# A change to a kernel

A Trainium2 kernel in Tile for eight cores. Each change is traced through the code before it is run; then its result is given, and at the end why.

## The inputs

From the reference program:

~~~python
D_MODEL = 1024
BATCH = 1
SEQ = 512
DEPTH = 2
SB_HEADS = 4
SB_HEAD_DIM = 64
Q_BLOCK = 128
RET_HEADS = 4
RET_QK_DIM = 64
RET_V_DIM = 128
RET_CHUNK = 128
ROPE_BASE = 10000.0
POOL_GROUPS = 4
POOL_GROUP_DIM = 64
POOL_WINDOWS = (2, 4, 8, 16)
N_BRANCHES = 3
D_FF = 2816
EPS = 1e-6
SB_W = SB_HEADS * SB_HEAD_DIM
RET_QK_W = RET_HEADS * RET_QK_DIM
RET_V_W = RET_HEADS * RET_V_DIM
POOL_W = POOL_GROUPS * POOL_GROUP_DIM
SPLITS = (SB_W, SB_W, SB_W, RET_QK_W, RET_QK_W, RET_V_W, RET_V_W, POOL_W, N_BRANCHES * D_MODEL)
D_IN = SB_W * 3 + RET_QK_W * 2 + RET_V_W * 2 + POOL_W + N_BRANCHES * D_MODEL
kernel_name = "hybrid_sb_retention_pool_macaron"
_drawn_inputs = setup_float32
def setup_float32(seed: int = 0) -> dict:
    key = jax.random.key(0)
    ks = jax.random.split(key, 20)
    def w(k, shape, fan_in):
        return jax.random.normal(k, shape, jnp.float32) * (fan_in ** -0.5)
    def gain(k, shape):
        return 1.0 + 0.02 * jax.random.normal(k, shape, jnp.float32)
    return {
        "x": jax.random.normal(ks[0], (BATCH, SEQ, D_MODEL), jnp.float32),
        "g_ffn1": gain(ks[1], (DEPTH, D_MODEL)),
        "w1_ffn1": w(ks[2], (DEPTH, D_MODEL, D_FF), D_MODEL),
        "w3_ffn1": w(ks[3], (DEPTH, D_MODEL, D_FF), D_MODEL),
        "w2_ffn1": w(ks[4], (DEPTH, D_FF, D_MODEL), D_FF),
        "g_mix": gain(ks[5], (DEPTH, D_MODEL)),
        "w_in": w(ks[6], (DEPTH, D_MODEL, D_IN), D_MODEL),
        "w_branch_sb": w(ks[7], (DEPTH, SB_W, D_MODEL), SB_W),
        "w_branch_ret": w(ks[8], (DEPTH, RET_V_W, D_MODEL), RET_V_W),
        "w_branch_pool": w(ks[9], (DEPTH, POOL_W, D_MODEL), POOL_W),
        "w_pool": w(ks[10], (DEPTH, POOL_GROUPS, POOL_GROUP_DIM, POOL_GROUP_DIM), POOL_GROUP_DIM),
        "pool_scale": gain(ks[11], (DEPTH, POOL_W)),
        "w_out": w(ks[12], (DEPTH, D_MODEL, D_MODEL), D_MODEL),
        "g_ffn2": gain(ks[13], (DEPTH, D_MODEL)),
        "w1_ffn2": w(ks[14], (DEPTH, D_MODEL, D_FF), D_MODEL),
        "w3_ffn2": w(ks[15], (DEPTH, D_MODEL, D_FF), D_MODEL),
        "w2_ffn2": w(ks[16], (DEPTH, D_FF, D_MODEL), D_FF),
        "g_final": gain(ks[17], (D_MODEL,)),
    }
def setup_float32(seed=0):
    import zlib
    import numpy as np
    out = dict(_drawn_inputs(seed))
    spreads = {}
    factors = {'g_ffn1': 4.123, 'pool_scale': 20.561, 'g_ffn2': 30.424, 'g_final': 23.808, 'g_mix': 3.659}
    for name, (base, spread) in spreads.items():
        noise = np.random.default_rng([zlib.crc32(name.encode()), seed]).standard_normal(out[name].shape)
        drawn = base * np.exp(spread * noise) if base else spread * noise
        out[name] = __import__('jax').numpy.asarray(drawn.astype(out[name].dtype))
    for name, factor in factors.items():
        out[name] = (out[name] * factor).astype(out[name].dtype)
    return out
def setup_inputs():
    return {k: jnp.asarray(v).astype(jnp.bfloat16) for k, v in setup_float32(0).items()}
~~~

## The kernel

This version passes the check below. Lines that stand in the diff are not repeated here, as marked.

~~~python
import numpy as np
import ml_dtypes
import concourse.bass as bass
from concourse import mybir
BF = mybir.dt.bfloat16
F32 = mybir.dt.float32
AF = mybir.ActivationFunctionType
OP = mybir.AluOpType
GROUPS = [list(range(8))]
MESH = ("core_a", "core_b", "hbm")
D = 1024
S = 512
L = 2
NC = 2
CH = S // NC
OT = CH // 8
NB = CH // 128
FF = 352
FT = [(0, 128), (128, 128), (256, 96)]
EPS = 1e-6
def input_shard_spec():
    return {
        "w1_ffn1": (None, None, MESH), "w3_ffn1": (None, None, MESH), "w2_ffn1": (None, MESH, None),
        "w1_ffn2": (None, None, MESH), "w3_ffn2": (None, None, MESH), "w2_ffn2": (None, MESH, None),
        "w_branch_sb": (None, None, MESH), "w_branch_ret": (None, None, MESH), "w_branch_pool": (None, None, MESH),
        "w_out": (None, MESH, None),
    }
def tables():
    half = 32
    inv = 10000.0 ** (-np.arange(half) / half)
    pos = np.arange(S)
    ang = pos[:, None] * inv[None, :]
    cos = np.concatenate([np.cos(ang), np.cos(ang)], 1).T
    sin = np.concatenate([np.sin(ang), np.sin(ang)], 1).T
    kt = np.zeros((4, 128, 2, S), np.float32)
    qt = np.zeros((8, 128, 2, NC, 128), np.float32)
    for h in range(4):
        lg = np.log(1.0 - 2.0 ** (-5.0 - h))
        dec = np.exp(pos * lg)
        kt[h, :64, 0] = 1.0
        kt[h, 64:, 0] = cos / dec / 8.0
        kt[h, 64:, 1] = sin / dec / 8.0
        for p in range(2):
            for c in range(NC):
                t = c * CH + p * 128 + np.arange(128)
                qt[2 * h + p, :64, 0, c] = 0.125
                qt[2 * h + p, 64:, 0, c] = cos[:, t] * dec[t]
                qt[2 * h + p, 64:, 1, c] = sin[:, t] * dec[t]
    msk = np.zeros((2, 128, 4, 128), np.float32)
    pool = np.zeros((8, 128, 5, 128), np.float32)
    kk, qq = np.arange(128)[:, None], np.arange(128)[None, :]
    for p in range(2):
        for j in range(2):
            dq = p * 128 + qq - (j * 128 + kk)
            msk[p, :, j] = np.where(dq > 0, 0.0, -1e30)
            msk[p, :, 2 + j] = np.where(dq >= 0, 1.0, 0.0)
        for g, win in enumerate((2, 4, 8, 16)):
            for i, (c, blk) in enumerate([(0, 0), (0, 1), (1, 1), (1, 2), (1, 3)]):
                t = c * CH + p * 128 + qq
                s = blk * 128 + kk
                cnt = np.minimum(t + 1, win)
                pool[2 * g + p, :, i] = np.where((s <= t) & (s > t - win), 1.0 / cnt, 0.0) - (s == t)
    swap = np.zeros((128, 128), np.float32)
    for i in range(32):
        swap[96 + i, 64 + i] = -1.0
        swap[64 + i, 96 + i] = 1.0
# ... lines 67 to 113 stand in the diff
        nc.vector.memset(nones[:], -1.0)
        epsb = wp.tile([128, 2], F32, name="epsb")
        nc.vector.memset(epsb[:, 0:1], EPS)
# ... lines 117 to 122 stand in the diff
                e = out
                while len(e.shape) > 2:
                    e = e[:, 0]
                nc.vector.memset(e[0:1, 0:1], 0.0)
            dma(out=out, in_=in_)
        paced = [False]
        def ffn_tiles(l, f):
            W[l][f"f{f}"] = (wp.tile([128, 8, FF], BF, name=f"w1_{l}{f}"), wp.tile([128, 8, FF], BF, name=f"w3_{l}{f}"),
                             wp.tile([128, 3, D], BF, name=f"w2_{l}{f}"))
        def load_ffn(l, f):
            w1, w3, w2 = W[l][f"f{f}"]
            for k0 in (0, 4):
                for t, n in ((w1, "w1"), (w3, "w3")):
                    src = ins[f"{n}_ffn{f}"][l].rearrange("(k p) n -> p k n", p=128)
                    yield 1.2, adma(out=t[:, k0:k0 + 4, :], in_=src[:, k0:k0 + 4, :])
            src = ins[f"w2_ffn{f}"][l]
            for k in range(2):
                yield 0.73, adma(out=w2[:, k, :], in_=src[k * 128:(k + 1) * 128, :])
            yield 0.73, adma(out=w2[0:96, 2, :], in_=src[256:352, :])
        def mix_tiles(l):
            t = (wp.tile([128, 8, 128], BF, name=f"wk{l}"), wp.tile([128, 8, 256], BF, name=f"wv{l}"),
                 wp.tile([128, 8, 256], BF, name=f"wq{l}"), wp.tile([128, 3, 8, 128], BF, name=f"wg{l}"),
                 wp.tile([128, 12, 128], BF, name=f"wb{l}"), wp.tile([128, D], BF, name=f"wo{l}"),
                 wp.tile([128, 128], BF, name=f"wpl{l}"), wp.tile([128, 1], F32, name=f"psc{l}"))
            wb, wpl = t[4], t[6]
            nc.gpsimd.memset(wb[64:128, 0:4, :], 0.0)
            nc.gpsimd.memset(wb[0:64, 8:12, :], 0.0)
            nc.gpsimd.memset(wpl[:], 0.0)
            W[l]["mix"] = t
        def load_mix(l):
            wk, wv, wq, wg, wb, wo, wpl, psc = W[l]["mix"]
            w = ins["w_in"][l].rearrange("(k p) n -> p k n", p=128)
            yield 0.73, adma(out=wk[:, :, 0:64], in_=w[:, :, bass.ds(256 + hh * 64, 64)])
            yield 0.73, adma(out=wk[:, :, 64:128], in_=w[:, :, bass.ds(1024 + hh * 64, 64)])
            yield 0.73, adma(out=wq[:, :, 0:64], in_=w[:, :, bass.ds(hh * 64, 64)])
            yield 0.73, adma(out=wq[:, :, 64:128], in_=w[:, :, bass.ds(768 + hh * 64, 64)])
            yield 1.46, adma(out=wq[:, :, 128:256], in_=w[:, :, bass.ds(1792 + hh * 128, 128)])
            yield 0.73, adma(out=wv[:, :, 0:64], in_=w[:, :, bass.ds(512 + hh * 64, 64)])
            yield 0.73, adma(out=wv[:, :, 64:128], in_=w[:, :, bass.ds(2304 + hh * 64, 64)])
            yield 1.46, adma(out=wv[:, :, 128:256], in_=w[:, :, bass.ds(1280 + hh * 128, 128)])
            if l == 0:
                yield 0.73, adma(out=ktab[:].rearrange("p a b -> p (a b)"), in_=kt_d[bass.ds(hh, 1)].rearrange("o p f -> (o p) f"))
                yield 0.5, adma(out=qtab[:].rearrange("p a b c -> p (a b c)"), in_=qt_d[bass.ds(pid, 1)].rearrange("o p f -> (o p) f"))
                yield 0.9, adma(out=mp[:].rearrange("p a b -> p (a b)"), in_=mp_d[bass.ds(pid, 1)].rearrange("o p f -> (o p) f"))
            yield 0.1, adma(out=wpl[64:128, 64:128], in_=ins["w_pool"][l, bass.ds(hh, 1)].rearrange("o c e -> (o c) e"))
            pscb = wp.tile([128, 1], BF, name=f"pscb{l}")
            yield 0.1, adma(out=pscb[64:128, :], in_=ins["pool_scale"][l, bass.ds(hh * 64, 64)].rearrange("(p o) -> p o", o=1))
            nc.gpsimd.tensor_copy(psc[64:128, :], pscb[64:128, :])
            for b in range(3):
                yield 1.46, adma(out=wg[:, b], in_=w[:, :, bass.ds(2560 + b * D + pid * 128, 128)])
            yield 0.4, adma(out=wb[0:64, 0:4, :], in_=ins["w_branch_sb"][l].rearrange("(h p) n -> p h n", p=64))
            yield 0.73, adma(out=wb[:, 4:8, :], in_=ins["w_branch_ret"][l].rearrange("(h p) n -> p h n", p=128))
            yield 0.4, adma(out=wb[64:128, 8:12, :], in_=ins["w_branch_pool"][l].rearrange("(h p) n -> p h n", p=64))
# ... lines 176 to 182 stand in the diff
            ffn_tiles(l, 2)
        ktab = wp.tile([128, 2, S], F32, name="ktab")
# ... lines 185 to 205 stand in the diff
            s = next(sems)
            inc = cc.remote_dma_broadcast_einops(dst, src, remote_sem=s, **kw)
            cc.wait_inc(s, inc, acquire=[dst])
        clock = [0.0]
        def mm(o, lhs, rhs, start, stop):
            n = 1
            for d in rhs.shape[1:]:
                n *= d
            clock[0] += max(0.03, n / 1950.0 + 0.003)
# ... lines 215 to 235 stand in the diff
                yield 0.1, LIGHT
        def norm_send(c, gi):
            x = xT[c]
            sq = sp.tile([128, 8, OT], BF, name=f"sq{c}", bufs=1)
            nc.scalar.activation(sq[:], x[:], AF.Square)
# ... lines 241 to 247 stand in the diff
            nc.scalar.activation(lg[:], ss[:, 0:OT], AF.Ln, scale=1.0 / D, bias=eps1)
            rs = sp.tile([128, OT], F32, name="rs")
            nc.scalar.activation(rs[:], lg[:], AF.Exp, scale=-0.5)
            hs = sp.tile([128, 8, OT], BF, name=f"hs{c}", bufs=1)
# ... lines 252 to 266 stand in the diff
                    mm(rv[:, k, b * 16:b * 16 + 16], rcv[c][b][:, k * 128:(k + 1) * 128], sel, True, True)
            nc.vector.tensor_tensor(xT[c][:], xT[c][:], rv, OP.add)
            yield from norm_send(c, gi)
        def sigmoid(e, src):
            nc.scalar.activation(e, src, AF.Exp, scale=-1.0)
            nc.scalar.activation(e, e, AF.Ln, bias=one1[:e.shape[0]])
            nc.scalar.activation(e, e, AF.Exp, scale=-1.0)
        def send_partial(c, b, lhs, w, ks):
            snd = sp.tile([128, D], BF, name="snd", bufs=2)
            yps = [ps.tile([128, 512], F32, name="yp", tag="mm", bufs=4) for n in range(2)]
            for part in ((range(ks - 1), [ks - 1]) if ks > 1 else ([0],)):
                for n in range(2):
                    for i in part:
                        mm(yps[n][:], lhs[i], w[i][:, n * 512:(n + 1) * 512], i == 0, i == ks - 1)
            nc.scalar.activation(snd[:, 0:512], yps[0][:], AF.Copy)
            nc.vector.tensor_copy(snd[:, 512:1024], yps[1][:])
            bcast(rcv[c][b][:], snd[:], rearrange="R (S t) f -> S (R t) f", sizes={"t": 16})
        def own_order(t):
            return t.rearrange("p (r b t) -> p r b t", b=NB, t=16)
        def by_block(t):
            return t.rearrange("p b (r t) -> p r b t", t=16)
        def ffn(l, f, c):
# ... lines 289 to 294 stand in the diff
            for j, (o, m) in enumerate(FT):
                ab = ps.tile([128, 2, CH], F32, name="ab", tag="mm", bufs=4)
                a = sp.tile([128, CH], F32, name=f"a{c}")
# ... lines 298 to 317 stand in the diff
            h = hT[c]
            hc = sp.tile([128, 8, NB, 128], BF, name="hc", bufs=1)
            for b in range(NB):
                nc.vector.tensor_copy(hc[:, :, b, :].rearrange("p k (r t) -> p r k t", t=OT), h[:, 4 * b:4 * b + 4, :, :])
            kp = ps.tile([128, 2, CH], F32, name="kp", tag="mm", bufs=4)
            for k in range(8):
                mm(kp[:, 0, :].rearrange("p (r t) -> p r t", t=OT), wk[:, k, :], h[:, :, k, :], k == 0, k == 7)
            kraw = sp.tile([128, CH], BF, name="kraw", bufs=1)
            nc.scalar.activation(kraw[:], kp[:, 0, :], AF.Copy)
            myh = sp.tile([128, 8, 128], BF, name="myh", bufs=1)
            nc.vector.tensor_copy(myh[:], hc[:, :, bass.ds(parv, 1), :].rearrange("p k o t -> p k (o t)"))
            qg = ps.tile([128, 4, 128], F32, name="qg", tag="mm", bufs=4)
# ... lines 330 to 372 stand in the diff
            nc.scalar.activation(ev, ev, AF.Exp, scale=-1.0)
# ... lines 374 to 427 stand in the diff
            for b in range(3):
                g = ps.tile([128, 2, CH], F32, name="gt", tag="mm", bufs=4)
                for k in range(8):
                    mm(g[:, 0, :].rearrange("p (r t) -> p r t", t=OT), wg[:, b, k, :], hT[c][:, :, k, :], k == 0, k == 7)
                gc = sp.tile([128, CH], F32, name=f"gs{c}{b}", bufs=1)
                nc.vector.tensor_scalar(gc[:], g[:, 0, :], -40.0, None, OP.max)
                sigmoid(gc[:], gc[:])
                gates[l, c, b] = gc
                yield 0, FILL
        def mix_b(l, c):
            wk, wv, wq, wg, wb, wo, wpl, psc = W[l]["mix"]
            m = []
            for b in range(3):
                bp = ps.tile([128, 2, CH], F32, name="bp", tag="mm", bufs=4)
                for h in range(4):
                    rhs = yT[c][:, 2 * h:2 * h + 2, 0 if b == 1 else 1, :]
                    mm(bp[:, 0, :].rearrange("p (r t) -> p r t", r=2), wb[:, 4 * b + h, :], rhs, h == 0, h == 3)
                t = gates[l, c, b]
                nc.vector.tensor_tensor(t[:], t[:], bp[:, 0, :], OP.mult)
                m.append(t)
                if b == 1:
# ... lines 449 to 484 stand in the diff
                yield from reduce_norm(c, 2 + l)
                fill = mix_gates(l, c)
                run_later.append(fill)
                yield from mix_a(l, c)
                for _ in fill:
# ... lines 490 to 501 stand in the diff
                    r = next(f, None)
                    if r is None:
                        run_later.remove(f)
                        continue
                    yield r
                    break
                else:
                    yield 0.3, FILL
        over = []
        def whole(c):
# ... lines 512 to 532 stand in the diff
~~~

## The check

Each version is built for the chip and then run in the instruction-level simulator with its race detector on. The run must end, and the outputs must be finite and agree with the reference within bounds. A version can fail by a data race, a semaphore race, a deadlock, NaN or inf, wrong values, a read of memory that it has not written, or a refusal by the build. The simulator fills memory that was never written with NaN and refuses most reads of bytes that still belong to an earlier tile. Tile gives a tile its slot at its first write; tiles of one tag take their slots in the order in which the code first writes them, while other ready work may be reordered; a deadlock over slots is found when the kernel is built. The race detector takes semaphore waits and drains, with what follows from them, as order. Queue order serves between TensorE's matmuls and transposes, except in the row-tile case below; on another engine it does not order a compute instruction's write after an earlier compute instruction's read, whatever the distance. It also counts as data races, when nothing orders them, two engines on one PSUM bank and 32-partition quadrant, reads included; two matmuls from different row tiles of one tiling mode into one bank and quadrant; and two Pool instructions in which different Q7 cores both read or both write the same 16 partitions, the cores being counted from each operand's start partition. A wait on an engine's compute instruction covers its earlier compute instructions. Most reads of SBUF or PSUM bytes last written under another tensor's name are refused, padding included.

## Change 1, to the kernel above

~~~diff
--- before.py
+++ after.py
@@ -67,47 +67,46 @@
     sel = np.zeros((128, 16), np.float32)
     for i in range(128):
         sel[i, i % 16] = 1.0
-    sel2 = np.zeros((128, NB, OT), np.float32)
+    sel2 = np.zeros((128, NB, 4, 128), np.float32)
     for i in range(128):
         for b in range(NB):
-            sel2[i, b, b * 16 + i % 16] = 1.0
+            for a in range(4):
+                sel2[i, b, a, a * 32 + b * 16 + i % 16] = 1.0
+    grp = np.where(kk % 32 == qq % 32, 1.0, 0.0)
     tri = np.where(kk > qq, -1.0, 0.0)
-    cb = np.concatenate([swap, tri, np.eye(128), sel, sel2.reshape(128, -1)], 1)
-    return kt, qt, msk, pool, cb.astype(np.float32)
+    cb = (np.concatenate([swap, tri, np.eye(128), sel], 1), np.concatenate([sel2.reshape(128, -1), grp], 1).astype(np.float32))
+    return kt, qt, msk, pool, cb[0].astype(np.float32), cb[1]
 def kernel(tc, ins, outs):
     nc = tc.nc
     out = outs[0]
     b16 = ml_dtypes.bfloat16
-    kt_np, qt_np, msk_np, pool_np, cb_np = tables()
+    kt_np, qt_np, msk_np, pool_np, cb_np, ce_np = tables()
     NCB = cb_np.shape[1]
     kt_d = nc.inline_tensor(kt_np.reshape(4, 128, 2 * S), name="kt_tab")
     qt_d = nc.inline_tensor(qt_np.reshape(8, 128, 2 * NC * 128), name="qt_tab")
     mp_np = np.concatenate([np.stack([msk_np[i % 2] for i in range(8)]), pool_np], 2)
     mp_d = nc.inline_tensor(mp_np.reshape(8, 128, 9 * 128).astype(b16), name="mp_tab")
     cb_d = nc.inline_tensor(cb_np.astype(b16), name="cb_tab")
+    ce_d = nc.inline_tensor(ce_np.astype(b16), name="ce_tab")
     id_d = nc.inline_tensor(np.eye(128, dtype=np.float32), name="id_tab")
     from contextlib import ExitStack
     with ExitStack() as st:
         wp = st.enter_context(tc.sbuf_pool(name="wp", bufs=1))
         sp = st.enter_context(tc.sbuf_pool(name="sp", bufs=2))
         ps = st.enter_context(tc.psum_pool(name="ps", bufs=1))
-        pid = nc.sync.partition_id()
-        hh = nc.sync.snap(pid // 2)
-        pidv = nc.vector.partition_id()
-        parv = nc.vector.snap(pidv % 2)
         dma = nc.sync.dma_start
+        yT = [wp.tile([128, 8, 2, 128], BF, name=f"yT{c}") for c in range(NC)]
+        xa = yT[0][:].rearrange("p (b r) a t -> p b (r a t)", b=NB)
+        for b in range(NB):
+            dma(out=xa[:, b, :], in_=ins["x"][0, b * 128:(b + 1) * 128, :])
         nc.scalar.preload_act_table_set("natural_log_exp_and_others")
-        xrow = wp.tile([NC * OT, D], BF, name="xrow")
-        for c in range(NC):
-            dma(out=xrow[c * OT:(c + 1) * OT, :], in_=ins["x"][0, bass.ds(c * CH + pid * OT, OT), :])
         cb = wp.tile([128, NCB], BF, name="cb")
         dma(out=cb[:], in_=cb_d[:, :])
         swap, tri, ident = cb[:, 0:128], cb[:, 128:256], cb[:, 256:384]
         sel = cb[:, 384:400]
-        sel2 = cb[:, 400:400 + NB * OT].rearrange("p (b t) -> p b t", b=NB)
         gains = wp.tile([48, 128], BF, name="gains")
         for i, n in enumerate(("g_ffn1", "g_mix", "g_ffn2")):
-            dma(out=gains[16 * i:16 * i + 16, :], in_=ins[n][:, :].rearrange("l (a b) -> (l a) b", b=128))
+            nc.scalar.dma_start(out=gains[16 * i:16 * i + 16, :], in_=ins[n][:, :].rearrange("l (a b) -> (l a) b", b=128))
         ones = wp.tile([128, 128], BF, name="ones")
         nc.vector.memset(ones[:], 1.0)
         nones = wp.tile([128, 128], BF, name="nones")
@@ -117,6 +116,11 @@
         nc.vector.memset(epsb[:, 1:2], 1.0)
         eps1 = epsb[:, 0:1]
         one1 = epsb[:, 1:2]
+        xrow = wp.tile([NC * OT, D], BF, name="xrow")
+        pid = nc.sync.partition_id()
+        hh = nc.sync.snap(pid // 2)
+        pidv = nc.vector.partition_id()
+        parv = nc.vector.snap(pidv % 2)
         W = [dict() for _ in range(L)]
         def adma(out, in_, gate=True):
             if paced[0] and gate:
@@ -176,7 +180,9 @@
             yield 0.73, adma(out=wo[:], in_=ins["w_out"][l])
         def load_last():
             yield 0.2, adma(out=identf[:], in_=id_d[:, :])
-            yield 0.2, adma(out=gfin[:], in_=ins["g_final"][:].rearrange("(o n) -> o n", o=1).broadcast_to([OT, D]))
+            yield 0.8, adma(out=ce[:], in_=ce_d[:, :])
+            for a in range(4):
+                yield 0.1, adma(out=gfin[a * OT:(a + 1) * OT, :], in_=ins["g_final"][a * 256:(a + 1) * 256].rearrange("(o n) -> o n", o=1).broadcast_to([OT, 256]))
         for l in range(L):
             ffn_tiles(l, 1)
             mix_tiles(l)
@@ -185,21 +191,23 @@
         qtab = wp.tile([128, 2, NC, 128], F32, name="qtab")
         mp = wp.tile([128, 9, 128], BF, name="mp")
         identf = wp.tile([128, 128], F32, name="identf")
-        gfin = wp.tile([OT, D], BF, name="gfin")
+        gfin = wp.tile([128, 256], BF, name="gfin")
+        ce = wp.tile([128, NB * 512 + 128], BF, name="ce")
+        sel2 = ce[:, 0:NB * 512].rearrange("p (b a m) -> p b a m", b=NB, a=4)
+        grp = ce[:, NB * 512:]
         neg, caus, band = mp[:, 0:2, :], mp[:, 2:4, :], mp[:, 4:9, :]
-        gp = ps.tile([128, 512], F32, name="gp", tag="sm", bufs=2)
+        gp = ps.tile([128, 512], F32, name="gp", tag="sm", bufs=1)
         gT = wp.tile([128, 6, 8], F32, name="gT")
         hT = [wp.tile([128, 8, 8, OT], BF, name=f"hT{c}") for c in range(NC)]
         rcv = [[wp.tile([128, D], BF, name=f"rcv{c}{b}") for b in range(NB)] for c in range(NC)]
-        yT = [wp.tile([128, 8, 2, 128], BF, name=f"yT{c}") for c in range(NC)]
         xT = [wp.tile([128, 8, OT], F32, name=f"xT{c}") for c in range(NC)]
         Q = [wp.tile([128, 2, 128], BF, name=f"Q{c}") for c in range(NC)]
         for c in range(NC):
             nc.gpsimd.memset(Q[c][:], 0.0)
         kTs = [[wp.tile([128, CH], BF, name=f"kT{l}{c}") for c in range(NC)] for l in range(L)]
-        vNs = [[[wp.tile([128, 256], BF, name=f"vN{l}{c}{b}") for b in range(NB)] for c in range(NC)] for l in range(L)]
+        vNs = [[wp.tile([128, NB, 256], BF, name=f"vN{l}{c}") for c in range(NC)] for l in range(L)]
         shared = [t[:] for t in hT + yT] + [t[:] for r in rcv for t in r]
-        nsem = NC * (3 * L * NB + 3 * L + L + 1)
+        nsem = NC * (3 * L * NB + 3 * L + L + 1) - 1
         cc = st.enter_context(tc.collective(replica_groups=GROUPS, shared_outs=shared, sems=nsem))
         sems = iter(cc.sems)
         def bcast(dst, src, **kw):
@@ -215,21 +223,18 @@
             nc.tensor.matmul(o, lhs, rhs, start=start, stop=stop)
         def run(streams):
             live = [dict(g=g, ready=r, rank=0, i=i) for i, (g, r) in enumerate(streams)]
-            last = None
             while live:
                 now = [s for s in live if s["ready"] <= clock[0] + 1e-9]
                 if not now:
                     clock[0] = min(s["ready"] for s in live)
                     continue
-                s = min(now, key=lambda s: (s["rank"], s is not last, s["i"]))
+                s = min(now, key=lambda s: (s["rank"], s["i"]))
                 try:
                     d, s["rank"] = next(s["g"])
                     s["ready"] = clock[0] + d
-                    if s["rank"] == 1:
-                        last = s
                 except StopIteration:
                     live.remove(s)
-        HEAVY, LIGHT, FILL = 1, 0, 2
+        HEAVY, LIGHT, FILL, CONT = 2, 0, 3, 1
         done = {}
         def until(key):
             while key not in done:
@@ -241,7 +246,7 @@
             xg = sp.tile([128, 8, OT], F32, name=f"xg{c}", bufs=1)
             nc.vector.tensor_tensor(xg[:], x[:], gT[:, gi, :].unsqueeze(2).broadcast_to([128, 8, OT]), OP.mult)
             yield 0.7, LIGHT
-            ss = ps.tile([128, 512], F32, name="ss", tag="sm", bufs=2)
+            ss = ps.tile([128, 512], F32, name="ss", tag="sm", bufs=1)
             for k in range(8):
                 mm(ss[:, 0:OT], ones[:], sq[:, k, :], k == 0, k == 7)
             lg = sp.tile([128, OT], F32, name="lg")
@@ -252,15 +257,38 @@
             nc.vector.tensor_tensor(hs[:], xg[:], rs[:].unsqueeze(1).broadcast_to([128, 8, OT]), OP.mult)
             bcast(hT[c][:], hs[:], repeat="R p k t -> S p R k t")
             yield 3.2, HEAVY
-        def start(c):
-            xp = ps.tile([128, 512], F32, name="xp", tag="sm", bufs=2)
+        def load_rows(c):
+            xp = ps.tile([128, 512], F32, name="xp", tag="sm", bufs=1)
             xv = xp[:, 0:8 * OT].rearrange("p (k t) -> p k t", k=8)
             for k in range(8):
                 mm(xv[:, k, :], xrow[:, k * 128:(k + 1) * 128], ident[0:NC * OT, c * OT:(c + 1) * OT], True, True)
             nc.vector.tensor_copy(xT[c][:], xv)
-            yield from norm_send(c, 0)
+        hA = sp.tile([128, 8, CH], BF, name="hA", tag="hc", bufs=1)
+        def start_whole():
+            xs = yT[1][:].rearrange("p (b r) a t -> p b (r a t)", b=NB)
+            st2 = sp.tile([128, 2 * NB], F32, name="st2", bufs=1)
+            for b in range(NB):
+                a = st2[:, b:b + 1]
+                r = st2[:, NB + b:NB + b + 1]
+                if b == 0:
+                    nc.scalar.activation(xs[:, b, :], xa[:, b, :], AF.Square, accum_out=a)
+                else:
+                    nc.vector.scalar_tensor_tensor(xs[:, b, :], xa[:, b, :], 1.0, xa[:, b, :], OP.mult, OP.mult, accum_out=a)
+                nc.scalar.activation(r, a, AF.Ln, scale=1.0 / D, bias=eps1)
+                nc.scalar.activation(r, r, AF.Exp, scale=-0.5)
+                nc.vector.tensor_scalar(xs[:, b, :], xa[:, b, :], r, None, OP.mult)
+            for b in range(NB):
+                for q in range(2):
+                    tp = ps.tile([128, 4, 128], F32, name="tp", tag="mm", bufs=4)
+                    for k in range(4):
+                        mm(tp[:, k, :], xs[:, b, (4 * q + k) * 128:(4 * q + k + 1) * 128], ident, True, True)
+                    if q == 0:
+                        nc.vector.tensor_tensor(hA[:, 4 * q:4 * q + 4, b * 128:(b + 1) * 128], tp[:], gT[:, 0, 4 * q:4 * q + 4].unsqueeze(2).broadcast_to([128, 4, 128]), OP.mult)
+                    else:
+                        for k in range(4):
+                            nc.scalar.activation(hA[:, 4 * q + k, b * 128:(b + 1) * 128], tp[:, k, :], AF.Copy, scale=gT[:, 0, 4 * q + k:4 * q + k + 1])
         def reduce_norm(c, gi):
-            rp = ps.tile([128, 512], F32, name="rp", tag="sm", bufs=2)
+            rp = ps.tile([128, 512], F32, name="rp", tag="sm", bufs=1)
             rv = rp[:, 0:8 * OT].rearrange("p (k t) -> p k t", k=8)
             for b in range(NB):
                 for k in range(8):
@@ -289,6 +317,7 @@
             w1, w3, w2 = W[l][f"f{f}"]
             u = sp.tile([128, 3, NB, 128], BF, name=f"u{c}", bufs=1)
             pend = None
+            hk = [hA[:, k, :] if (l, f, c) == (0, 1, 0) else hT[c][:, :, k, :] for k in range(8)]
             def tail(j, m, a, s, ab):
                 nc.vector.scalar_tensor_tensor(a[:m], a[:m], 0.5, s[:m], OP.mult, OP.mult)
                 nc.vector.tensor_tensor(by_block(u[:m, j]), own_order(a[:m]), own_order(ab[:m, 1, :]), OP.mult)
@@ -298,20 +327,21 @@
                 s = sp.tile([128, CH], F32, name=f"s{c}")
                 for i, w in enumerate((w1, w3)):
                     for k in range(8):
-                        mm(ab[:m, i, :].rearrange("p (r t) -> p r t", t=OT), w[:, k, o:o + m], hT[c][:, :, k, :], k == 0, k == 7)
+                        o_ = ab[:m, i, :] if len(hk[k].shape) == 2 else ab[:m, i, :].rearrange("p (r t) -> p r t", t=OT)
+                        mm(o_, w[:, k, o:o + m], hk[k], k == 0, k == 7)
                     if i == 0:
-                        nc.vector.tensor_scalar(a[:m], ab[:m, 0, :], -40.0, None, OP.max)
-                        sigmoid(s[:m], a[:m])
+                        yield 0, CONT
                         if pend:
                             tail(*pend)
-                        yield 0, HEAVY
+                nc.vector.tensor_scalar(a[:m], ab[:m, 0, :], -40.0, None, OP.max)
+                sigmoid(s[:m], a[:m])
                 pend = (j, m, a, s, ab)
-                yield (0.4 if j == 2 else 0), HEAVY
+                yield (0.6 if j == 2 else 0), (CONT if j == 2 else HEAVY)
             tail(*pend)
             for b in range(NB):
                 send_partial(c, b, [u[:m, j, b, :] for j, (o, m) in enumerate(FT)],
                              [w2[:m, j, :] for j, (o, m) in enumerate(FT)], 3)
-                yield (0 if b == 0 else 2.3), (HEAVY if b == 0 else LIGHT)
+                yield (0 if b == 0 else 2.3), (CONT if b == 0 else LIGHT)
         def mix_a(l, c):
             wk, wv, wq, wg, wb, wo, wpl, psc = W[l]["mix"]
             nkb = NB * (c + 1)
@@ -330,43 +360,49 @@
             for i in range(2):
                 for k in range(8):
                     mm(qg[:, i, :], wq[:, k, i * 128:(i + 1) * 128], myh[:, k, :], k == 0, k == 7)
-                if i == 0:
-                    qraw = sp.tile([128, 128], BF, name="qraw", bufs=1)
-                    nc.scalar.activation(qraw[:], qg[:, 0, :], AF.Copy)
+            qraw = sp.tile([128, 128], BF, name="qraw", bufs=1)
+            nc.scalar.activation(qraw[:], qg[:, 0, :], AF.Copy)
             gm = sp.tile([128, 128], F32, name=f"gm{c}", bufs=1)
             nc.vector.tensor_scalar(gm[:], qg[:, 1, :], -40.0, None, OP.max)
-            mm(kp[:, 1, :], swap, kraw[:], True, True)
-            mm(qg[:, 2, :], swap, qraw[:], True, True)
+            yield 0, CONT
+            vp = ps.tile([128, NB, 256], F32, name="vp", tag="mm", bufs=4)
+            for b in range(NB):
+                for k in range(8):
+                    mm(vp[:, b, :], hc[:, k, b, :], wv[:, k, :], k == 0, k == 7)
+                if b == 0:
+                    mm(kp[:, 1, :], swap, kraw[:], True, True)
+                    mm(qg[:, 2, :], swap, qraw[:], True, True)
             kT = kTs[l][c]
             t0 = slice(c * CH, (c + 1) * CH)
-            r1 = sp.tile([128, CH], F32, name="r1", bufs=1)
-            r2 = sp.tile([128, CH], F32, name="r2", bufs=1)
-            nc.vector.tensor_tensor(r1[:], kp[:, 0, :], ktab[:, 0, t0], OP.mult)
-            nc.vector.tensor_tensor(r2[:], kp[:, 1, :], ktab[:, 1, t0], OP.mult)
-            nc.vector.tensor_tensor(kT[:], r1[:], r2[:], OP.add)
             q1 = sp.tile([128, 128], F32, name="q1", bufs=1)
             q2 = sp.tile([128, 128], F32, name="q2", bufs=1)
             nc.vector.tensor_tensor(q1[:], qg[:, 0, :], qtab[:, 0, c, :], OP.mult)
             nc.vector.tensor_tensor(q2[:], qg[:, 2, :], qtab[:, 1, c, :], OP.mult)
             nc.vector.tensor_tensor(Q[c][0:64, 0, :], q1[0:64], q2[0:64], OP.add)
             nc.vector.tensor_tensor(Q[c][64:128, 1, :], q1[64:128], q2[64:128], OP.add)
-            vp = ps.tile([128, NB, 256], F32, name="vp", tag="mm", bufs=4)
-            for b in range(NB):
-                for k in range(8):
-                    mm(vp[:, b, :], hc[:, k, b, :], wv[:, k, :], k == 0, k == 7)
-                nc.scalar.activation(vNs[l][c][b][:], vp[:, b, :], AF.Copy)
-            yield 0, LIGHT
+            r1 = sp.tile([128, CH], F32, name="r1", bufs=1)
+            r2 = sp.tile([128, CH], F32, name="r2", bufs=1)
+            nc.vector.tensor_tensor(r1[:], kp[:, 0, :], ktab[:, 0, t0], OP.mult)
+            nc.vector.tensor_tensor(r2[:], kp[:, 1, :], ktab[:, 1, t0], OP.mult)
+            nc.vector.tensor_tensor(kT[:], r1[:], r2[:], OP.add)
+            nc.scalar.activation(vNs[l][c][:], vp[:], AF.Copy)
+            sg = sp.tile([128, 128], F32, name="sg", bufs=1)
+            sigmoid(sg[:], gm[:])
+            yield 0.5, LIGHT
             if c:
-                yield from until(("z", l, c - 1))
+                yield from until(("att", l, c - 1))
             kTa = [kTs[l][j // NB][:, (j % NB) * 128:(j % NB) * 128 + 128] for j in range(nkb)]
-            vN = [vNs[l][j // NB][j % NB] for j in range(nkb)]
-            zz = ps.tile([128, 4, 2, 128], F32, name="zz", tag="at", bufs=1)
+            vN = [vNs[l][j // NB][:, j % NB, :] for j in range(nkb)]
+            zz = ps.tile([128, 4, 128], F32, name="zz", bufs=1)
+            rr = ps.tile([128, 4, 128], F32, name="rr", bufs=1)
             for j in range(nkb):
                 d = j - (nkb - 2)
-                mm(zz[:, j].rearrange("p a b -> p (a b)"), kTa[j], Q[c][:].rearrange("p a b -> p (a b)"), True, d < 0)
+                mm(zz[:, j, :], kTa[j], Q[c][:, 0, :], True, d < 0)
                 if d >= 0:
-                    mm(zz[:, j, 0, :], ident, neg[:, d, :], False, True)
-            z = zz[:, 0:nkb, 0, :]
+                    mm(zz[:, j, :], ident, neg[:, d, :], False, True)
+            for j in range(nkb):
+                mm(rr[:, j, :], kTa[j], Q[c][:, 1, :], True, True)
+            z = zz[:, 0:nkb, :]
             e = sp.tile([128, 4, 128], F32, name="e", bufs=1)
             ev = e[:, 0:nkb, :]
             nc.scalar.activation(ev, z, AF.Abs)
@@ -374,54 +410,47 @@
             nc.scalar.activation(ev, ev, AF.Ln, bias=one1)
             pr = sp.tile([128, 4, 128], BF, name="pr", bufs=1)
             if nkb > 2:
-                nc.vector.tensor_copy(pr[:, 0:nkb - 2, :], zz[:, 0:nkb - 2, 1, :])
-            nc.vector.tensor_tensor(pr[:, nkb - 2:nkb, :], zz[:, nkb - 2:nkb, 1, :], caus, OP.mult)
+                nc.vector.tensor_copy(pr[:, 0:nkb - 2, :], rr[:, 0:nkb - 2, :])
+            nc.vector.tensor_tensor(pr[:, nkb - 2:nkb, :], rr[:, nkb - 2:nkb, :], caus, OP.mult)
+            nc.vector.tensor_tensor(gm[:], gm[:], sg[:], OP.mult)
             yield 0.9, LIGHT
-            if c:
-                yield from until(("att", l, c - 1))
-            yp = ps.tile([128, 4, 128], F32, name="yq", tag="sm", bufs=2)
+            yp = ps.tile([128, 4, 128], F32, name="yq", bufs=1)
             for j in range(nkb):
                 mm(yp[:, 1, :], vN[j][:, 128:256], pr[:, j, :], j == 0, j == nkb - 1)
             ys = sp.tile([128, 2, 128], BF, name="ys")
             pb = [(0, 0), (1, 1)] if c == 0 else [(2, 1), (3, 2), (4, 3)]
             for i, (t, j) in enumerate(pb):
                 mm(yp[:, 2, :], vN[j][:, 0:128], band[:, t, :], i == 0, i == len(pb) - 1)
+            y2 = sp.tile([128, 128], BF, name="y2", bufs=1)
+            nc.scalar.activation(y2[:], yp[:, 1, :], AF.Square)
+            pd = sp.tile([128, 128], BF, name="pd", bufs=1)
+            nc.vector.tensor_copy(pd[:], yp[:, 2, :])
             spl = sp.tile([128, 4, 128], BF, name="spl", bufs=1)
             nc.vector.scalar_tensor_tensor(spl[:, 0:nkb, :], z, 0.0, ev, OP.max, OP.add)
             lb = sp.tile([128, 4, 128], F32, name="lb", bufs=1)
             nc.vector.scalar_tensor_tensor(lb[:, 0:nkb, :], z, 0.0, ev, OP.min, OP.subtract)
-            done["z", l, c] = 1
-            pd = sp.tile([128, 128], BF, name="pd", bufs=1)
-            nc.vector.tensor_copy(pd[:], yp[:, 2, :])
-            y2 = sp.tile([128, 128], BF, name="y2", bufs=1)
-            nc.scalar.activation(y2[:], yp[:, 1, :], AF.Square)
-            sg = sp.tile([128, 128], F32, name="sg", bufs=1)
-            sigmoid(sg[:], gm[:])
-            yield 0.8, LIGHT
-            af = ps.tile([128, 4, 128], F32, name="af", tag="sm", bufs=2)
+            yield 0.9, LIGHT
+            mm(yp[:, 0, :], ones[:], y2[:], True, True)
+            mm(yp[:, 3, :], wpl[:], pd[:], True, True)
             for j in range(nkb):
                 for i in range(j, nkb):
-                    mm(af[:, j, :], tri if i == j else nones[:], spl[:, i, :], i == j, i == nkb - 1)
-            nc.vector.tensor_tensor(lb[:, 0:nkb, :], lb[:, 0:nkb, :], af[:, 0:nkb, :], OP.add)
+                    mm(rr[:, j, :], tri if i == j else nones[:], spl[:, i, :], i == j, i == nkb - 1)
+            nc.vector.tensor_tensor(lb[:, 0:nkb, :], lb[:, 0:nkb, :], rr[:, 0:nkb, :], OP.add)
+            lr = sp.tile([128, 128], F32, name="lr", bufs=1)
+            nc.scalar.activation(lr[:], yp[:, 0, :], AF.Ln, scale=1.0 / 128, bias=eps1)
+            nc.scalar.activation(lr[:], lr[:], AF.Exp, scale=-0.5)
             wt = sp.tile([128, 4, 128], BF, name="wt", bufs=1)
             nc.scalar.activation(wt[:, 0:nkb, :], lb[:, 0:nkb, :], AF.Exp)
-            yp2 = ps.tile([128, 4, 128], F32, name="yq2", tag="sm", bufs=2)
-            mm(yp2[:, 0, :], ones[:], y2[:], True, True)
-            mm(yp2[:, 1, :], wpl[:], pd[:], True, True)
-            nc.vector.tensor_tensor(gm[:], gm[:], sg[:], OP.mult)
-            lr = sp.tile([128, 128], F32, name="lr", bufs=1)
-            nc.scalar.activation(lr[:], yp2[:, 0, :], AF.Ln, scale=1.0 / 128, bias=eps1)
-            nc.scalar.activation(lr[:], lr[:], AF.Exp, scale=-0.5)
-            nc.scalar.activation(ys[64:128, 1, :], yp2[64:128, 1, :], AF.Copy, scale=psc[64:128, :])
+            nc.scalar.activation(ys[64:128, 1, :], yp[64:128, 3, :], AF.Copy, scale=psc[64:128, :])
             nc.vector.tensor_tensor(gm[:], gm[:], lr[:], OP.mult)
             nc.vector.tensor_tensor(ys[:, 0, :], gm[:], yp[:, 1, :], OP.mult)
-            yield 1.0, LIGHT
+            yield 1.3, LIGHT
             for j in range(nkb):
-                mm(yp[:, 0, :], vN[j][:, 0:128], wt[:, j, :], j == 0, j == nkb - 1)
-            nc.vector.tensor_copy(ys[0:64, 1, :], yp[0:64, 0, :])
+                mm(rr[:, 0, :], vN[j][:, 0:128], wt[:, j, :], j == 0, j == nkb - 1)
+            nc.vector.tensor_copy(ys[0:64, 1, :], rr[0:64, 0, :])
+            bcast(yT[c][:], ys[:], repeat="R p a t -> S p R a t")
             done["att", l, c] = 1
-            bcast(yT[c][:], ys[:], repeat="R p a t -> S p R a t")
-            yield 2.5, HEAVY
+            yield 2.8, HEAVY
         gates = {}
         def mix_gates(l, c):
             wg = W[l]["mix"][3]
@@ -449,36 +478,44 @@
                     nc.vector.tensor_tensor(m[0][:], m[0][:], m[1][:], OP.add)
             mg = sp.tile([128, NB, 128], BF, name="mg", bufs=1)
             nc.vector.tensor_tensor(by_block(mg[:]), own_order(m[0][:]), own_order(m[2][:]), OP.add)
-            yield 0.6, HEAVY
+            yield 0.6, CONT
             for b in range(NB):
                 send_partial(c, b, [mg[:, b, :]], [wo[:]], 1)
             yield 2.3, LIGHT
+        xN = [sp.tile([128, 256], F32, name=f"xN{c}", tag=f"xN{c}", bufs=1) for c in range(NC)]
+        def to_rows(c):
+            yp = ps.tile([128, 512], F32, name="fx", tag="sm", bufs=1)
+            for a in range(4):
+                for k in range(2):
+                    mm(yp[a * 32:a * 32 + 32, k * 128:(k + 1) * 128], xT[c][:, 2 * a + k, :], identf[:], True, True)
+            nc.vector.tensor_copy(xN[c][:], yp[:, 0:256])
+            clock[0] += 1.6
         def finish(c):
-            acc = sp.tile([OT, 2], F32, name="acc")
-            junk = sp.tile([OT, 512], BF, name="junk", bufs=1)
-            yps = []
-            for n in range(2):
-                yp = ps.tile([128, 512], F32, name="fy", tag="mm", bufs=4)
-                for b in range(NB):
-                    mm(yp[:OT, :], sel2[:, b, :], rcv[c][b][:, n * 512:(n + 1) * 512], b == 0, False)
-                for k in range(4):
-                    mm(yp[:OT, k * 128:(k + 1) * 128], xT[c][:, 4 * n + k, :], identf[:], False, k == 3)
-                nc.scalar.activation(junk[:], yp[:OT, :], AF.Square, accum_out=acc[:, n:n + 1])
-                yps.append(yp)
-            sm = sp.tile([OT, 1], F32, name="sm1")
-            nc.vector.tensor_tensor(sm[:], acc[:, 0:1], acc[:, 1:2], OP.add)
-            nc.scalar.activation(sm[:], sm[:], AF.Ln, scale=1.0 / D, bias=eps1[:OT])
-            nc.scalar.activation(sm[:], sm[:], AF.Exp, scale=-0.5)
-            o = sp.tile([OT, D], BF, name="o", bufs=1)
-            for n in range(2):
-                sl = slice(n * 512, (n + 1) * 512)
-                nc.vector.scalar_tensor_tensor(o[:, sl], yps[n][:OT, :], sm[:], gfin[:, sl], OP.mult, OP.mult)
-            na = 128 // OT
+            yp = ps.tile([128, 512], F32, name="fy", tag="sm", bufs=1)
+            for b in range(NB):
+                for a in range(4):
+                    mm(yp[:, 0:256], sel2[:, b, a, :], rcv[c][b][:, a * 256:(a + 1) * 256], b + a == 0, b + a == NB + 2)
+            nc.vector.tensor_tensor(xN[c][:], xN[c][:], yp[:, 0:256], OP.add)
+            junk = sp.tile([128, 256], F32, name="junk", tag="r1", bufs=1)
+            acc = sp.tile([128, 2], F32, name="acc")
+            nc.scalar.activation(junk[:], xN[c][:], AF.Square, accum_out=acc[:, 0:1])
+            accb = sp.tile([128, 2], BF, name="accb")
+            nc.vector.tensor_copy(accb[:, 0:1], acc[:, 0:1])
+            nc.vector.tensor_tensor(accb[:, 1:2], acc[:, 0:1], accb[:, 0:1], OP.subtract)
+            yield 0.9, LIGHT
+            sy = ps.tile([128, 512], F32, name="fs", tag="sm", bufs=1)
+            mm(sy[:, 0:1], grp, accb[:, 0:1], True, False)
+            mm(sy[:, 0:1], grp, accb[:, 1:2], False, True)
+            nc.scalar.activation(acc[:, 1:2], sy[:, 0:1], AF.Ln, scale=1.0 / D, bias=eps1)
+            nc.scalar.activation(acc[:, 1:2], acc[:, 1:2], AF.Exp, scale=-0.5)
+            o = sp.tile([128, 256], BF, name="o", tag="kraw", bufs=1)
+            nc.vector.scalar_tensor_tensor(o[:], xN[c][:], acc[:, 1:2], gfin[:], OP.mult, OP.mult)
             fin = hT[c][:].rearrange("p r k t -> p r (k t)")
-            bcast(fin, o[:], repeat="R t (a f) -> S (a t) R f", sizes={"a": na})
-            dst = out[0, c * CH:(c + 1) * CH, :].rearrange("(r t) (a f) -> a t r f", t=OT, a=na)
-            for a in range(na):
+            bcast(fin, o[:], repeat="R p f -> S p R f")
+            dst = out[0, c * CH:(c + 1) * CH, :].rearrange("(r t) (a f) -> a t r f", t=OT, a=4)
+            for a in range(4):
                 dma(out=dst[a], in_=fin[a * OT:(a + 1) * OT])
+        run_later = []
         def chunk(c):
             for l in range(L):
                 yield from ffn(l, 1, c)
@@ -490,12 +527,13 @@
                     yield 0, HEAVY
                 yield from mix_b(l, c)
                 yield from reduce_norm(c, 4 + l)
+                if l + 1 == L:
+                    to_rows(c)
                 yield from ffn(l, 2, c)
                 if l + 1 < L:
                     yield from reduce_norm(c, l + 1)
                 else:
-                    finish(c)
-        run_later = []
+                    yield from finish(c)
         def filler():
             while len(over) < NC:
                 for f in list(run_later):
@@ -512,21 +550,26 @@
             yield from chunk(c)
             over.append(c)
         def loader():
-            for d, _ in load_ffn(0, 1):
-                pass
+            ld = load_ffn(0, 1)
+            for _ in range(4):
+                next(ld)
+            yield 0.0, LIGHT
             paced[0] = True
-            yield 0.0, LIGHT
-            for g, pace in ((load_mix(0), 1.2), (load_ffn(0, 2), 1.8), (load_ffn(1, 1), 2.2), (load_mix(1), 2.2), (load_ffn(1, 2), 2.2), (load_last(), 2.0)):
+            for g, pace in ((ld, 1.2), (load_mix(0), 1.2), (load_ffn(0, 2), 1.8), (load_ffn(1, 1), 2.2), (load_mix(1), 2.2), (load_ffn(1, 2), 2.2), (load_last(), 2.0)):
                 for d, _ in g:
                     yield d * pace, LIGHT
         E = mybir.EngineType
         with tc.manual_schedule(engines={E.PE, E.Activation, E.DVE, E.Pool}):
             ld = loader()
             next(ld)
+            for c in range(NC):
+                dma(out=xrow[c * OT:(c + 1) * OT, :], in_=ins["x"][0, bass.ds(c * CH + pid * OT, OT), :])
             nc.tensor.matmul(gp[:, 0:48], gains[:], ident[0:48, 0:48], start=True, stop=True)
             nc.vector.tensor_copy(gT[:].rearrange("p a b -> p (a b)"), gp[:, 0:48])
-            for c in range(NC):
-                for _ in start(c):
-                    pass
+            start_whole()
+            load_rows(1)
+            for _ in norm_send(1, 0):
+                pass
+            load_rows(0)
             clock[0] = 0.0
-            run([(whole(0), 0.0), (whole(1), 2.0), (filler(), 0.0), (ld, 0.0)])
+            run([(whole(0), 0.0), (whole(1), 5.0), (filler(), 0.0), (ld, 0.0)])
~~~

### Trace

1. The diff, in order.
 - Tables: `sel2` becomes [128, 2, 4, 128], `grp` is new, and both move to `ce`.
 - Head: `yT` is allocated early and `yT[0]` holds `x`. The gains DMAs go to the scalar queue, and `xrow` loads later.
 - `gfin` becomes [128, 256]. The `sm` tag drops to 1 buffer, `vNs` merges blocks, and `nsem` is one less.
 - `run` loses `last`; the ranks are now LIGHT 0, CONT 1, HEAVY 2, FILL 3.
 - `start` becomes `load_rows` plus `start_whole`, with `hA` on tag `hc`.
 - `ffn`, `mix_a`: yields move; `mix_b`: one yield changes rank, from HEAVY to CONT. `zz`, `rr`, `yq` get one bank each.
 - `to_rows` and `finish` are rewritten.
 - `loader` emits only four DMAs up front. Chunk 1 starts at 5.0 instead of 2.0.

2. PSUM banks: `mm` 4, `sm` 1, `zz` 1, `rr` 1, `yq` 1 make 8, the whole PSUM. `zz` [128, 4, 128] fp32 is 2 KiB, one bank each. The count fits.

3. Is accumulation in `rr` and `yp` sound? Each group `rr[:, j, :]` runs from `i == j` to `i == nkb - 1` before the next starts. The Trainium skill's PSUM page says `first_mm` clears the bits of the bank, not its data, so finished columns survive. In `finish`, only (b,a) = (0,0) starts and only (1,3) gives `b + a == NB + 2` = 4, so the group closes once.

4. Does `hA` match the token order? `hT` columns are (r, t) with t = 32, the natural order within the chunk; `hA[:, k, b*128:...]` is natural as well, and both are 256 columns. Tag `hc` needs 4096 bytes in both uses.

5. Could a peer write `yT[0]` while `xa` is being read? A peer's `yT` send follows its mixing, which needs `hT` from every core. That in turn needs this core's partials, computed from `hA`, hence after the reads of `xa` and `xs`. The chain closes it.

6. `nsem`: per chunk 3L·NB partials, 3L norms, L `yT` sends and 1 final send. Chunk 0 skips its first norm send, hence the minus 1. The count agrees.

7. Is each weight DMA emitted before its first reader? Order comes from `run`, so it can be traced by hand. A 256-column matmul costs 0.1343, so eight cost 1.074; a 128-column one costs 0.0686; a three-piece `send_partial` costs 1.593. The loader (L) yields `d * pace` with pace 1.2; c0 and c1 are the chunks.
 - 0: c0 runs w1 to 1.07. L emits `w2` piece 0, ready 1.95.
 - c0 to 2.15, L `w2` 1; c0 to 3.22, L `w2` 2; c0 to 4.30, L `wk` 1 (ready 5.17).
 - c0 to 5.37. c1 is ready at 5.0 with rank 0 and a lower index than L: to 6.45. L `wk` 2 (7.32).
 - c0 to 7.52, ready 8.12. L `wq` 1 (8.40). c1 to 8.59. L `wq` 2 (9.47).
 - c0 sends to 10.19. L `wq` 3 (11.94). c0 sends to 11.78, LIGHT, ready 14.08.

8. Continuing.
 - c1 to 12.86, L `wv` 1; c1 to 13.93, L `wv` 2 (14.81); c1 to 15.00.
 - c0 `reduce_norm`, 16 × 0.03, to 15.48, ready 16.18. L `wv` 3 (17.24). c1 to 16.56, ready 17.16.
 - c0 `ss` to 16.80, then `yield 3.2, HEAVY`, ready 20.00. The filler finds `run_later` empty and yields twice.
 - c1 sends to 18.75. L `ktab` (19.63). c1 sends to 20.35, ready 22.65. L `qtab` (20.95).
 - c0 executes `run_later.append(fill)` and begins `mix_a`: kp and qg to 22.52, CONT. `wk` and `wq` are already emitted.
 - L `mp` (23.60). c0 runs vp and the two swaps to 24.87, then `yield 0.5, LIGHT`, ready 25.37.
 - c1 `reduce_norm` to 25.35, ready 26.05. L emits `wpl`, ready 25.47.

9. Who is ready at 25.35? c0 waits to 25.37, c1 to 26.05 and L to 25.47. The filler has been ready since about 17.4 with rank FILL, so `run` picks it. `r = next(f, None)` enters `mix_gates(0, 0)`, whose first work is `mm(..., wg[:, b, k, :], ...)` with b = 0.

10. Has `wg[:, 0]` been written by then? Its only writer is `yield 1.46, adma(out=wg[:, b], ...)` in `load_mix`, which comes after `wpl` and `pscb`. The loader has only just emitted `wpl`. `mix_tiles` memsets `wb` and `wpl`, not `wg`. The matmul is therefore emitted before any write of `wg`.

11. Does the 0.02 gap decide this? If c0 went first, its `zz`/`rr` segment of six matmuls ends near 25.78 and next becomes ready at 26.68. L then emits `pscb`, ready at 25.90, with c1 waiting to about 26.05. The filler is again alone and again precedes `wg`. The result does not hang on that margin.

12. Why this is new: the old loader issued all of `load_ffn(0, 1)` before time 0, and its mixing loads began at once. Three paced `w2` pieces now come first, about 3.2 later on this clock. The gates generator never checks that the load has been issued; only the pacing did that.

13. Remaining places. `to_rows` reads `identf`, which is emitted last by `load_last`, while its reader moved ahead of the last `ffn`. That is a similar exposure, but far later. `grp`, `gfin` and the output rearrangement agree in shape: partition a·32+t, column 256a+f.

14. Weighing: PSUM, semaphores and layouts hold. The emission order is fixed when the kernel is built, so the read of `wg` ahead of its first write is certain and comes first. The forecast is a read of memory never written, whether met at the build or as NaN-filled bytes.

Verdict before the run: it reads memory that it has not written, or goes out of bounds (chance of passing: 12 in 100).

### Result

The version read memory that it had not written, or went out of bounds.

~~~text
concourse.bass_interp.WorkerFailure: Worker process crashed during simulation: 2 (exit code 1), 3 (exit code 1), 6 (exit code 1), 7 (exit code 1)
Worker 2 raised RuntimeError: Attempt to read data for sbuf tensor wg0_132 (id: 20) accessed memory that's uninitialized
(The other workers' errors are in this exception's `raised`, and on stderr.)
~~~

## Trying a fix

Step 10 found this fault: the message's `wg0_132` is likely the layer-0 `wg` tile, first read by `mix_gates(0, 0)`. A repair must emit the load before its reader. Pulling the loader on demand does so without undoing the pacing; `identf` and the other weights need it too.

~~~diff
--- before.py
+++ after.py
@@ -169,4 +169,5 @@
                 yield 0.5, adma(out=qtab[:].rearrange("p a b c -> p (a b c)"), in_=qt_d[bass.ds(pid, 1)].rearrange("o p f -> (o p) f"))
                 yield 0.9, adma(out=mp[:].rearrange("p a b -> p (a b)"), in_=mp_d[bass.ds(pid, 1)].rearrange("o p f -> (o p) f"))
+            done["in", l] = 1
             yield 0.1, adma(out=wpl[64:128, 64:128], in_=ins["w_pool"][l, bass.ds(hh, 1)].rearrange("o c e -> (o c) e"))
             pscb = wp.tile([128, 1], BF, name=f"pscb{l}")
@@ -174,4 +175,5 @@
             nc.gpsimd.tensor_copy(psc[64:128, :], pscb[64:128, :])
             for b in range(3):
+                done["wg", l, b] = 1
                 yield 1.46, adma(out=wg[:, b], in_=w[:, :, bass.ds(2560 + b * D + pid * 128, 128)])
             yield 0.4, adma(out=wb[0:64, 0:4, :], in_=ins["w_branch_sb"][l].rearrange("(h p) n -> p h n", p=64))
@@ -237,4 +239,7 @@
         HEAVY, LIGHT, FILL, CONT = 2, 0, 3, 1
         done = {}
+        def need(key):
+            while key not in done:
+                next(ld, None)
         def until(key):
             while key not in done:
@@ -316,4 +321,6 @@
         def ffn(l, f, c):
             w1, w3, w2 = W[l][f"f{f}"]
+            if (l, f) != (0, 1):
+                need(("ld", 3 * l + 2 * (f - 1)))
             u = sp.tile([128, 3, NB, 128], BF, name=f"u{c}", bufs=1)
             pend = None
@@ -339,4 +346,5 @@
                 yield (0.6 if j == 2 else 0), (CONT if j == 2 else HEAVY)
             tail(*pend)
+            need(("ld", 3 * l + 2 * (f - 1)))
             for b in range(NB):
                 send_partial(c, b, [u[:m, j, b, :] for j, (o, m) in enumerate(FT)],
@@ -345,4 +353,5 @@
         def mix_a(l, c):
             wk, wv, wq, wg, wb, wo, wpl, psc = W[l]["mix"]
+            need(("in", l))
             nkb = NB * (c + 1)
             h = hT[c]
@@ -432,4 +441,5 @@
             yield 0.9, LIGHT
             mm(yp[:, 0, :], ones[:], y2[:], True, True)
+            need(("wg", l, 0))
             mm(yp[:, 3, :], wpl[:], pd[:], True, True)
             for j in range(nkb):
@@ -456,4 +466,5 @@
             wg = W[l]["mix"][3]
             for b in range(3):
+                need(("wg", l, b))
                 g = ps.tile([128, 2, CH], F32, name="gt", tag="mm", bufs=4)
                 for k in range(8):
@@ -465,4 +476,5 @@
                 yield 0, FILL
         def mix_b(l, c):
+            need(("ld", 3 * l + 1))
             wk, wv, wq, wg, wb, wo, wpl, psc = W[l]["mix"]
             m = []
@@ -485,4 +497,5 @@
         xN = [sp.tile([128, 256], F32, name=f"xN{c}", tag=f"xN{c}", bufs=1) for c in range(NC)]
         def to_rows(c):
+            need(("ld", 6))
             yp = ps.tile([128, 512], F32, name="fx", tag="sm", bufs=1)
             for a in range(4):
@@ -556,7 +569,8 @@
             yield 0.0, LIGHT
             paced[0] = True
-            for g, pace in ((ld, 1.2), (load_mix(0), 1.2), (load_ffn(0, 2), 1.8), (load_ffn(1, 1), 2.2), (load_mix(1), 2.2), (load_ffn(1, 2), 2.2), (load_last(), 2.0)):
+            for i, (g, pace) in enumerate(((ld, 1.2), (load_mix(0), 1.2), (load_ffn(0, 2), 1.8), (load_ffn(1, 1), 2.2), (load_mix(1), 2.2), (load_ffn(1, 2), 2.2), (load_last(), 2.0))):
                 for d, _ in g:
                     yield d * pace, LIGHT
+                done["ld", i] = 1
         E = mybir.EngineType
         with tc.manual_schedule(engines={E.PE, E.Activation, E.DVE, E.Pool}):
~~~

`need` advances the same loader until the wanted mark is set, and each `wg` mark is set in the resume that emits its DMA, so no guarded reader precedes its load. It never waits on the clock, so it cannot spin against `yield 0, HEAVY`. No tile or semaphore is added. Forced loads bring their small Vector memsets forward, which depend on no reader. The main risk is a second fault in the new head or in `finish` that the crash hid. Chance of passing: 77 in 100.

The patched version passed the check.

The patched version passed in the simulator (not run on a chip), so the loads now precede their guarded readers. The patch cures the fault and keeps the head and the paced loader. It gives up some pacing: `need(("in", 0))` in `mix_a` pulls `mp` and `wpl` forward, and a stage mark also emits the next stage's first load. That `identf` and the other weights "need it too" was not shown; no run tested those hunks alone.

## Why change 1 failed

The rule that decides the case is that a read emitted before every write of its tile has no producer to wait for. It follows from the order in which the code emits instructions at build time, which `run` fixes here. Before the change only the timing of the replayed schedule, the early start of the mixing loads included, put them ahead of `mix_gates`; no line tied it to them.

A chip would be harmed too (not run): the matmul would take leftover SBUF bytes as gate weights.

The trace in hindsight. The forecast was right, by the real cause. Steps 7 to 10 decided it, and their costs and times recount. Step 11's alternative also recounts: 25.78, 25.90 and 26.68. Step 6's total is 41 semaphores, as `nsem` gives.

Step 13 is loose in one detail: `load_last` is the last generator that the loader runs, but `identf` is the first load it emits, ahead of `ce` and `gfin`.

The result settles step 14's open choice: the simulator refused the read as uninitialized, while running and not at the build. Step 13's second exposure, `to_rows` reading `identf` before `load_last`, is guarded in the patched version by `need(("ld", 6))`; whether it would have failed without that guard was not run.

To carry over. When a change delays or re-paces weight loads emitted by a cooperative scheduler at build time, check for each consumer, fillers above all, that its load is emitted first: either a guard in the code ensures it, or the scheduler's clock must be replayed up to the first read.
